# A change to a kernel

A Trainium2 kernel in raw Bass for eight cores. Each change is traced through the code before it is run; then its result is given, and at the end why.

## The inputs

From the reference program:

~~~python
D_MODEL = 1024
BATCH = 8
SEQ = 2048
DEPTH = 1
DEC_BATCH = 128
DEC_SEQ = 8
D_CONF = D_MODEL
CONF_K = 31
D_RNN = 5 * D_MODEL // 4
RNN_BLOCKS = 8
RNN_BLK = D_RNN // RNN_BLOCKS
RNN_K = 4
LRU_C = 8.0
D_FF = 3 * D_MODEL
FFN_K = 3
N_MOD = 6
EPS = 1e-6
IN_SPLITS = [D_CONF, 2 * D_CONF, 2 * D_CONF + D_RNN, 2 * D_CONF + 2 * D_RNN, 2 * D_CONF + 2 * D_RNN + D_MODEL]
D_IN = 2 * D_CONF + 2 * D_RNN + 2 * D_MODEL
def setup_inputs(seed: int = 0) -> dict:
    key = jax.random.key(seed)
    ks = jax.random.split(key, 40)
    f32 = jnp.float32
    nrm = lambda k, shape, scale: jax.random.normal(k, shape, f32) * scale
    L = DEPTH
    u_a = jax.random.uniform(ks[0], (L, D_RNN), f32, 0.9, 0.999)
    s = u_a ** (1.0 / LRU_C)
    lru_lambda = jnp.log(s / (1.0 - s))
    return {
        "x_prompt": nrm(ks[1], (BATCH, SEQ, D_MODEL), 1.0),
        "x_sample": nrm(ks[2], (DEC_BATCH, DEC_SEQ, D_MODEL), 1.0),
        "state_conf_conv": nrm(ks[3], (L, DEC_BATCH, CONF_K - 1, D_CONF), 0.5),
        "state_rnn_conv": nrm(ks[4], (L, DEC_BATCH, RNN_K - 1, D_RNN), 0.5),
        "state_rnn_h": nrm(ks[5], (L, DEC_BATCH, D_RNN), 0.5),
        "state_ffn_conv": nrm(ks[6], (L, DEC_BATCH, FFN_K - 1, 2 * D_FF), 0.5),
        "c_prompt": nrm(ks[7], (BATCH, D_MODEL), 1.0),
        "c_sample": nrm(ks[8], (DEC_BATCH, D_MODEL), 1.0),
        "w_ada": nrm(ks[9], (L, D_MODEL, N_MOD * D_MODEL), 0.5 * D_MODEL ** -0.5),
        "b_ada": nrm(ks[10], (L, N_MOD * D_MODEL), 0.02),
        "g_norm1": 1.0 + nrm(ks[11], (L, D_MODEL), 0.02),
        "w_in": nrm(ks[12], (L, D_MODEL, D_IN), D_MODEL ** -0.5),
        "w_conf_dw": nrm(ks[13], (L, CONF_K, D_CONF), CONF_K ** -0.5),
        "b_conf_dw": nrm(ks[14], (L, D_CONF), 0.02),
        "g_conf_ln": 1.0 + nrm(ks[15], (L, D_CONF), 0.02),
        "b_conf_ln": nrm(ks[16], (L, D_CONF), 0.02),
        "w_conf_out": nrm(ks[17], (L, D_CONF, D_MODEL), D_CONF ** -0.5),
        "w_rnn_conv": nrm(ks[18], (L, RNN_K, D_RNN), RNN_K ** -0.5),
        "b_rnn_conv": nrm(ks[19], (L, D_RNN), 0.02),
        "w_rg": nrm(ks[20], (L, RNN_BLOCKS, RNN_BLK, RNN_BLK), RNN_BLK ** -0.5),
        "b_rg": nrm(ks[21], (L, D_RNN), 0.02),
        "w_ig": nrm(ks[22], (L, RNN_BLOCKS, RNN_BLK, RNN_BLK), RNN_BLK ** -0.5),
        "b_ig": nrm(ks[23], (L, D_RNN), 0.02),
        "lru_lambda": lru_lambda,
        "w_rnn_out": nrm(ks[24], (L, D_RNN, D_MODEL), D_RNN ** -0.5),
        "w_out": nrm(ks[25], (L, D_MODEL, D_MODEL), D_MODEL ** -0.5),
        "g_norm2": 1.0 + nrm(ks[26], (L, D_MODEL), 0.02),
        "w_up": nrm(ks[27], (L, D_MODEL, 2 * D_FF), D_MODEL ** -0.5),
        "w_ffn_dw": nrm(ks[28], (L, FFN_K, 2 * D_FF), FFN_K ** -0.5),
        "b_ffn_dw": nrm(ks[29], (L, 2 * D_FF), 0.02),
        "w_down": nrm(ks[30], (L, D_FF, D_MODEL), D_FF ** -0.5),
        "g_final": 1.0 + nrm(ks[31], (D_MODEL,), 0.02),
    }
~~~

## The kernel

This version passes the check below. Parts that the changes do not touch are left out, as marked.

~~~python
import contextlib
import numpy as np
import concourse.bass as bass
import concourse.mybir as mybir
from concourse.bass_utils import run_bass_kernel_spmd
F32 = mybir.dt.float32
BF16 = mybir.dt.bfloat16
AF = mybir.ActivationFunctionType
ALU = mybir.AluOpType
NCORES = 8
D = 1024
T = 2048
NS = 16
TS = 8
DR = 1280
DFF = 3072
NPASS = 2
EPS = 1e-6
KC = 31
PVO = {}
_o = 0
for _n, _w in [("g1", 8), ("g2", 8), ("gf", 8), ("gln", 8), ("bln", 8),
# ... lines 23 to 26 left out
NPV = _o
STO = {}
# ... lines 29 to 33 left out
NST = _o
def gate_klist():
    out = []
    for j in range(10):
        lo, hi = 128 * j, 128 * j + 127
        g_lo, g_hi = lo // 160, hi // 160
        k_lo, k_hi = (160 * g_lo) // 128, (160 * g_hi + 159) // 128
        out.append(list(range(k_lo, k_hi + 1)))
    return out
KLIST = gate_klist()
PW = (896, 1152)
W = (1024, 1152)
CBASE = (0, 1024)
NCMAX = 1152
class Tile:
    def __init__(self, t, c0, cn, ns):
        self.t, self.c0, self.cn, self.ns = t, c0, cn, ns
        self.pn = cn - ns
    def of(self, buf, ch):
        return buf[:, ch, self.c0:self.c0 + self.cn]
NB = (4 + 112 + NS * 5, 4 + 144)
NV = (128, 144)
NW = (192, 144)
LTILES = ((0, 512), (512, 512)), ((0, 432), (432, 432), (864, 288))
TILES = ([Tile(0, 0, 512, 0), Tile(1, 512, 512, 128)], [Tile(t, 384 * t, 384, 0) for t in range(3)])
def by_phase(ap, n):
    return ap.rearrange("p (q n) -> p n q", n=n)
def by_sample(ap):
    return ap.rearrange("p (s t) -> p s t", t=TS)
class Counts:
    def __init__(self, known=None):
        self.known = known
        self.n = {}
        self.at_ = {}
        self.sems = {}
    def up(self, sem, *key):
        self.n[sem] = self.n.get(sem, 0) + 1
        self.at_[key] = (sem, self.n[sem])
        return 1
    def landed(self, sem, *key):
        self.n[sem] = self.n.get(sem, 0) + 16
        self.at_[key] = (sem, self.n[sem])
        return 16
    def also(self, key, *other):
        self.at_[other] = self.at_[key]
    def at(self, *key):
        if self.known is None:
            return self.sems["none"], 0
        sem, v = self.known[key]
        return self.sems[sem], v
class Gate:
    def __init__(self, e):
        self.e = e
        self.met = {}
    def wait_ge(self, sem, v):
        if v > self.met.get(sem.name, 0):
            self.met[sem.name] = v
            self.e.wait_ge(sem, v)
class Step:
    def __init__(self, kind, p, i=0, t=0):
        self.kind, self.p, self.i, self.t = kind, p, i, t
        self.w, self.ps, self.tb, self.stt = [], {}, {}, []
NWB, PF = 11, 9
NRX = 7
GD = 8
class Plan:
    def __init__(self):
# ... lines 101 to 111 left out
        for t in range(2):
            self.step("xn", 0, 0, t)
        self.sq(0, 1, 0)
        self.stat(0, 1, 0)
        for k in range(8):
            self.ada(8 + k)
            self.ada(k)
            if k > 0:
                self.nrm(0, 1, 0, k - 1)
            if k == 5:
                self.sq(0, 1, 1)
                self.stat(0, 1, 1)
        self.nrm(0, 1, 0, 7)
        for k in range(8):
# ... lines 126 to 128 left out
        self.step("conf in", 0)
        for p in range(NPASS):
            self.mix(p)
            self.ffn(p)
    def step(self, kind, p, i=0, t=0):
        s = Step(kind, p, i, t)
        self.steps.append(s)
        return s
    def slab(self, s, key, kc=8):
        if key not in self.slab_of:
            self.slab_of[key] = len(self.slabs)
            self.slabs.append((key[1:], kc))
        s.w.append(self.slab_of[key])
        self.last_use[self.slab_of[key]] = s
    def bank(self, s, key, n=1):
        s.ps[key] = self.npsum
        self.npsum += n
    def gt(self, s, key=0):
        s.tb[key] = self.ngt
        self.ngt += 1
    def ft(self, s, key=0):
        s.tb[key] = self.nft
        self.nft += 1
    def ht(self, s):
        s.tb[0] = self.nht
        self.nht += 1
    def sq(self, p, w, t):
        s = self.step("sq", p, w, t)
        s.before = self.sq_user
        self.sq_user = ("stat", p, w, t)
    def stat(self, p, w, t):
        s = self.step("stat", p, w, t)
        self.bank(s, 0)
        s.stt = [self.nst]
        self.nst += 1
        self.rstd[p, w, t] = s.stt[0]
    def ada(self, fc):
        s = self.step("ada", 0, fc)
        self.slab(s, (0, "w_ada", fc))
        self.bank(s, 0)
    def nrm(self, p, w, t, ch):
        s = self.step("nrm", p, ch, t)
        s.which = w
        s.stt = [self.rstd[p, w, t]]
        self.gt(s)
    def nrms(self, p, w):
        s = self.step("nrms", p, 0, 1)
        s.which = w
        s.stt = [self.rstd[p, w, 1]]
    def fin(self, p, t):
        for ch in range(8):
            self.step("fin", p, ch, t).stt = [self.rstd[p, 3, t]]
        self.step("store", p, 0, t)
    def proj(self, kind, p, i, key, kc=8):
        s = self.step(kind, p, i)
        self.slab(s, (p,) + key, kc)
        self.bank(s, 0, len(TILES[p]))
        return s
    def rx(self, p, j):
        s = self.proj("rx", p, j, ("w_in", 16 + j))
        self.ht(s)
        self.step("conv4", p, j).tb = s.tb
    def glu(self, p, ch):
        s = self.step("glu", p, ch)
        for n, key in (("g", 8 + ch), ("v", ch)):
            self.slab(s, (p, "w_in", key))
            self.bank(s, n, len(TILES[p]))
        self.ht(s)
    def mx(self, p, ch):
        for half in range(2):
            self.step("mx", p, ch, half)
    def conv(self, p, ch):
        for half in range(2):
            self.bank(self.step("conv", p, ch, half), 0, 2)
    def bounce(self, p, u, v):
        s = self.step("bounce", p)
        s.u, s.v = u, v
    def mga(self, p, f):
        self.proj("mga", p, f, ("w_in", 36 + f))
    def rnn(self, p, j):
        self.proj("rg", p, j, ("w_in", 26 + j))
        s = self.step("gates", p, j)
        for n, w in (("r", "w_rg"), ("i", "w_ig")):
            self.slab(s, (p, w, j), 3)
            self.bank(s, n, len(TILES[p]))
        self.step("sqrt", p, j)
    def lnsq(self, p, t):
        s = self.step("lnsq", p, 0, t)
        s.before = self.sq_user
        self.sq_user = ("ln stat", p, t)
    def lnstat(self, p, t):
        s = self.step("lnstat", p, 0, t)
        self.bank(s, "s")
        self.bank(s, "q")
    def mix(self, p):
        nt = len(TILES[p])
        self.nht = 0
        left = list(range(16, 40)) if p == 0 else []
        def adas(n):
            for _ in range(n):
                if left:
                    self.ada(left.pop(0))
        for j in range(3):
            self.rx(p, j)
            if p > 0 and j < len(TILES[p - 1]):
                self.stat(p - 1, 3, j)
                if j + 1 < len(TILES[p - 1]):
                    self.sq(p - 1, 3, j + 1)
                self.fin(p - 1, j)
            ch = j - (p > 0)
            if 0 <= ch < 2:
                self.step("halo", p, ch)
                self.glu(p, ch)
                self.bounce(p, ch, None)
        self.mx(p, 0)
        for j in range(9):
            if j < 6:
                self.step("halo", p, j + 2)
            self.rnn(p, j)
            if j < 8:
                self.conv(p, j)
            if j < 7:
                self.mx(p, j + 1)
            self.step("scan", p, j)
            if j < 6:
                self.glu(p, j + 2)
            if j < 8:
                self.bounce(p, j + 2 if j < 6 else None, j)
            if j < 7:
                self.rx(p, j + 3)
            if j == 8:
                self.mga(p, 4)
            adas(1)
        self.lnsq(p, 0)
        self.rnn(p, 9)
        self.lnstat(p, 0)
        self.lnsq(p, 1)
        self.mga(p, 5)
        self.lnstat(p, 1)
        self.mga(p, 6)
        if nt == 3:
            self.lnsq(p, 2)
            self.lnstat(p, 2)
        self.step("lnrstd", p)
        self.mga(p, 7)
        self.step("scan", p, 9)
        for ch in range(8):
            self.step("ln", p, ch)
            if ch % 2 == 0:
                self.mga(p, ch // 2)
        self.step("xload", p)
        for f in range(8):
            adas(2)
            self.proj("co", p, f, ("w_co", f))
            s = self.step("yb", p, f)
            self.slab(s, (p, "w_ro", f, 0), 5)
            self.slab(s, (p, "w_ro", f, 1), 5)
            self.slab(s, (p, "w_in", 44 + f))
            self.bank(s, "m", nt)
            self.bank(s, "y", nt)
            for t in range(nt):
                self.gt(s, t)
        for t in range(nt):
            for f in range(8):
                s = self.step("out", p, f, t)
                self.slab(s, (p, "w_out", f))
                self.bank(s, 0)
                if f == 1 and t > 0:
                    self.stat(p, 2, t - 1)
                if f >= 2 and t > 0:
                    self.nrm(p, 2, t - 1, f - 2)
            if t > 0:
                for ch in (6, 7):
                    self.nrm(p, 2, t - 1, ch)
            self.sq(p, 2, t)
    def up(self, p, n, v, t=None):
        s = self.step("up", p, 24 * v + n, t)
        self.slab(s, (p, "w_up", 24 * v + n))
        self.bank(s, 0, len(TILES[p]) if t is None else 1)
        if not t:
            self.ft(s)
            self.first[24 * v + n] = s.tb
        s.tb = self.first[24 * v + n]
        s.sl = 2 * (n % 2) + v
    def taps(self, p, n, v):
        s = self.step("taps", p, 24 * v + n)
        s.tb = self.first[24 * v + n]
        s.sl = 2 * (n % 2) + v
    def mul(self, p, n):
        s = self.step("mul", p, n)
        s.tb = {"g": self.first[n][0], "v": self.first[24 + n][0]}
    def down(self, p, q, f, t=None):
        s = self.step("down", p, f, t)
        s.q = q
        self.slab(s, (p, "w_dn", q, f))
        self.bank(s, 0, len(TILES[p]) if t is None else 1)
    def ffn(self, p):
        nt = len(TILES[p])
        self.nft = 0
        self.first = {}
        for t in range(nt):
            for n in (0, 1):
                for v in (0, 1):
                    self.up(p, n, v, t)
            if t == 0:
                self.stat(p, 2, nt - 1)
                if p == 0:
                    self.nrms(p, 2)
                for ch in range(8):
                    self.nrm(p, 2, nt - 1, ch)
        self.taps(p, 0, 0)
        self.taps(p, 0, 1)
        self.taps(p, 1, 0)
        self.mul(p, 0)
        self.taps(p, 1, 1)
        left = list(range(40, 48)) if p == 0 else []
        for n in range(2, 24):
            self.up(p, n, 0)
            self.taps(p, n, 0)
            self.mul(p, n - 1)
            self.up(p, n, 1)
            self.taps(p, n, 1)
            if left:
                self.ada(left.pop(0))
            if n >= 9:
                self.down(p, (n - 9) // 8, (n - 9) % 8)
            if p + 1 < NPASS and n == 17:
                self.step("xn", p + 1, 0, 0)
            if p + 1 < NPASS and n == 22:
                self.sq(p + 1, 1, 0)
            if p + 1 < NPASS and n == 23:
                self.stat(p + 1, 1, 0)
        self.mul(p, 23)
        self.down(p, 1, 7)
        if p + 1 < NPASS:
            nn = len(TILES[p + 1])
            for t in range(1, nn):
                self.step("xn", p + 1, 0, t)
            for ch in range(8):
                self.nrm(p + 1, 1, 0, ch)
            for f in range(8):
                self.down(p, 2, f)
                if f >= 4 and f - 3 < nn:
                    self.sq(p + 1, 1, f - 3)
                if f >= 5 and f - 4 < nn:
                    self.stat(p + 1, 1, f - 4)
                    for ch in range(8):
                        self.nrm(p + 1, 1, f - 4, ch)
            self.sq(p, 3, 0)
        else:
            for t in range(nt):
                for f in range(8):
                    self.down(p, 2, f, t)
                    if f == 1 and t > 0:
                        self.stat(p, 3, t - 1)
                        self.fin(p, t - 1)
                self.sq(p, 3, t)
            self.stat(p, 3, nt - 1)
            self.fin(p, nt - 1)
class Part:
    def __init__(self, ps, c0, cn, t, sh, s=False):
        self.ps, self.c0, self.cn, self.t, self.sh, self.s = ps, c0, cn, t, sh, s
    def of(self, buf):
        return self.sh(buf[:, self.c0:self.c0 + self.cn])
def build_program(nc, dram, known):
    plan = Plan()
    C = Counts(known)
    top = [16640]
    def alloc(name, shape, dt, at=None):
        nb = int(np.prod(shape[1:])) * (4 if dt == F32 else 2)
        nb = (nb + 63) // 64 * 64
        if at is None:
            at = top[0]
            top[0] += nb
        assert at + nb <= 229376, (name, at + nb)
        ends[name] = at + nb
        return nc.alloc_sbuf_tensor_at(name, list(shape), dt, offset=at).ap()
    ends = {}
    PV = alloc("PV", [128, NPV], F32)
    CNEG = alloc("CNEG", [128, 20], F32)
    HB = alloc("HB", [128, 20], F32)
    HBA = alloc("HBA", [128, 8], F32)
    MSKF = alloc("MSKF", [128, 128], F32)
    CTs = alloc("CTs", [128, 8, 17], F32)
    MSK = alloc("MSK", [128, 128], BF16)
    ONES = alloc("ONES", [128, 128], BF16)
    CTb = alloc("CTb", [128, 8, 17], BF16)
    MOD = alloc("MOD", [128, 48, 17], F32)
    ST = alloc("ST", [128, NST], F32)
    CSN = alloc("CSN", [128, 8, NS * TS], BF16)
    UH = alloc("UH", [128, 8, 32], BF16)
    WT = alloc("WT", [128, 64, 40], BF16)
    RXH = alloc("RXH", [128, 10, 3], BF16)
    UPH = alloc("UPH", [128, 48, 2], BF16)
    HCAR = alloc("HCAR", [128, 10], F32)
    FX = alloc("FX", [128, 16], F32)
    FG = alloc("FG", [128, NS * TS], F32)
    EPSB = alloc("EPSB", [128, 1], F32)
    H = alloc("H", [128, 8, NCMAX], BF16)
    WB = alloc("WB", [128, NWB, 8 * 128], BF16)
    vat = top[0]
    STAT = [alloc("STAT%d" % i, [128, 512], F32) for i in range(4)]
    V8 = [alloc("V8%d" % i, [128, 8, 144], BF16, at=vat + 2304 * i) for i in range(3)]
    gat = top[0]
    GT = [alloc("GT%d" % i, [128, 512], F32) for i in range(4)]
    uat = top[0]
    SQ = alloc("SQ", [128, 8, 512], BF16)
    xat = top[0]
    X = alloc("X", [128, 8, NCMAX], F32)
    yat = top[0]
    YA = alloc("YA", [128, 8, NCMAX], BF16)
    rat = top[0]
    top[0] = xat
    BT = [[alloc("B%s%d" % (n, i), [128, NCMAX], F32) for n in ("R", "I", "A")] for i in range(2)]
    MX = [alloc("MX0", [128, 20, 128], BF16), alloc("MX1", [128, 20, 128], BF16, at=gat)]
    U8 = [alloc("U80", [128, 8, 196], BF16, at=uat), alloc("U81", [128, 8, 196], BF16, at=uat + 3136), alloc("U82", [128, 8, 196], BF16)]
    LT = [alloc("LT%d" % i, [128, NCMAX], F32, at=xat + 6 * 4 * NCMAX + 4 * NCMAX * i) for i in range(2)]
    assert top[0] <= yat and ends["LT1"] <= yat
    top[0] = yat
    FT = [alloc("FT%d" % i, [128, NCMAX], F32) for i in range(4)]
    top[0] = rat
    UC = alloc("UC", [128, 8, 8 * NB[0]], BF16)
    RX = alloc("RX", [128, NRX, 3 + PW[1]], BF16)
# ... lines 452 to 454 left out
    MEAN = alloc("MEAN", [128, NCMAX], F32, at=mat)
    RSTD = alloc("RSTD", [128, NCMAX], F32, at=mat + 4 * NCMAX)
    assert mat + 8 * NCMAX <= rat + 2 * 8 * 8 * NB[0] + NRX * 2 * (3 + PW[1])
    HG = alloc("HG", [128, 10, NCMAX], BF16)
    CSB = alloc("CSB", [128, 8, NS * 32], BF16, at=hat + 6 * 2 * NCMAX)
    top[0] = rat
    GV = alloc("GV", [128, 24, NCMAX], BF16)
    UPB = alloc("UPB", [128, 4, 2 + PW[1]], BF16)
    FS = alloc("FS", [128, 8, NS * TS], F32, at=rat + 20 * 2 * NCMAX)
    XN = [[alloc("XN00", [128, 8, 512], F32, at=yat), alloc("XN01", [128, 8, 512], F32, at=rat)],
          [alloc("XN10", [128, 8, 384], F32, at=rat), alloc("XN11", [128, 8, 384], F32, at=rat + 12288),
           alloc("XN12", [128, 8, 384], F32, at=yat)]]
    PS = nc.alloc_psum_tensor("psb", [128, 8 * 512], F32).ap()
    def pv(name, i, w=1):
        o = PVO[name] + i
        return PV[:, o:o + w]
    def st(name):
        o, w = STO[name]
        return ST[:, o:o + w]
    def ps1(n, cn):
        return PS[:, (n % 8) * 512:(n % 8) * 512 + cn]
    same = lambda a: a
    def runs(p, n0):
# ... lines 478 to 493 left out
        return out
    def cut(p, part):
        if p > 0 or part.c0 + part.cn <= PW[0]:
            return [part]
        n = PW[0] - part.c0
        return [Part(part.ps[:, 0:n], part.c0, n, part.t, same),
                Part(by_sample(part.ps[:, n:n + NS * TS]), PW[0], NS * TS, part.t, by_sample, True)]
    def parts(p, n0):
        return [c for r in runs(p, n0) for c in cut(p, r)]
    def flat(p):
        a = [Part(None, 0, PW[p], len(TILES[p]) - 1, same)]
        if p == 0:
            a.append(Part(None, PW[0], NS * TS, 1, by_sample, True))
        return a
    def one(p, t, n):
        tl = TILES[p][t]
        return Part(ps1(n, tl.cn), tl.c0, tl.cn, t, same)
    def windows(buf2, h, part, j):
        if part.s:
            o = h + PW[0]
            return buf2[:, o:o + NS * (h + TS)].rearrange("p (s w) -> p s w", w=h + TS)[:, :, j:j + TS]
        return part.sh(buf2[:, part.c0 + j:part.c0 + j + part.cn])
    def hist_s(buf2, h, j, n):
        o = h + PW[0]
        return buf2[:, o:o + NS * (h + TS)].rearrange("p (s w) -> p s w", w=h + TS)[:, :, j:j + n]
    def old(p, ch):
        return UC[:, ch, 0:8 * NB[p]].rearrange("p (q n) -> p q n", n=NB[p])[:, :, 0:4]
    def final(p, ch):
        n = PW[p] // 8
        return UC[:, ch, 0:8 * NB[p]].rearrange("p (q n) -> p q n", n=NB[p])[:, :, n:n + 4]
    def samples(ch):
        return UC[:, ch, 0:8 * NB[0]].rearrange("p (q n) -> p q n", n=NB[0])[:, :, 116:196].rearrange("p q (s w) -> p q s w", w=5)
    def mod_s(sec, ch):
        return MOD[:, sec * 8 + ch, 0:16].unsqueeze(2).to_broadcast([128, NS, TS])
    def mod_p(sec, ch):
        return MOD[:, sec * 8 + ch, 16:17]
    def wsrc(m):
        key, kc = plan.slabs[m]
        return dram[key[0]][key[1]] if len(key) == 2 else dram[key[0]][key[1], key[2]]
    def wb(m):
        return WB[:, m % NWB, :].rearrange("p (k f) -> p k f", f=128)
    SEMS = ["none", "consts", "fs_in", "rs_in", "h_in", "cs_in", "wt_in", "cs_old", "cs_new", "st_out", "x_in", "xn_in0", "xn_in1", "xn_in2",
# ... lines 536 to 542 left out
    def pe_program(e):
        g = Gate(e)
        def bank(n):
            if n >= 8:
                g.wait_ge(*C.at("bank free", n - 8))
        def proj(s, sem, name, unit, ks, rhs, ready, ts=None):
            p = s.p
            n = unit
            for tl in (TILES[p] if ts is None else ts):
                bank(n)
                for x, (m, k) in enumerate(ks):
                    g.wait_ge(*C.at("slab in", m))
                    ready(x, tl)
                    mm = e.matmul(ps1(n, tl.cn), lhsT=wb(m)[:, k, :], rhs=rhs(x, tl), start=x == 0, stop=x == len(ks) - 1)
                mm.then_inc(C.sems[sem], C.up(sem, name, p, s.i, tl.t))
                n += 1
            for m, k in ks:
                if plan.last_use[m] is s:
                    C.also((name, p, s.i, tl.t), "slab", m)
        def k8(m):
            return [(m, k) for k in range(8)]
        def h_ready(p, which):
            def ready(k, tl):
                g.wait_ge(*C.at("H", p, which, k, tl.t))
                if tl.ns:
                    g.wait_ge(*C.at("H s", p, which))
            return ready
        h_of = lambda k, tl: tl.of(H, k)
        g.wait_ge(*C.at("ONES"))
        for s in plan.steps:
            p, i, kind = s.p, s.i, s.kind
            if kind == "stat":
                n = s.ps[0]
                tl = TILES[p][s.t]
                bank(n)
                for ch in range(8):
                    g.wait_ge(*C.at("SQ", p, i, s.t, ch))
                    mm = e.matmul(ps1(n, tl.cn), lhsT=ONES, rhs=SQ[:, ch, 0:tl.cn], start=ch == 0, stop=ch == 7)
                mm.then_inc(C.sems["pe_stats"], C.up("pe_stats", "stat", p, i, s.t))
            elif kind == "ada":
                n = s.ps[0]
                m = s.w[0]
# ... lines 585 to 587 left out
                for k in range(8):
                    mm = e.matmul(ps1(n, 17), lhsT=wb(m)[:, k, :], rhs=CTb[:, k, :], start=k == 0, stop=k == 7)
                mm.then_inc(C.sems["pe_mod"], C.up("pe_mod", "ada", i))
                C.also(("ada", i), "slab", m)
            elif kind == "rx":
                proj(s, "pe_rnn", "rx", s.ps[0], k8(s.w[0]), h_of, h_ready(p, 1))
# ... lines 594 to 616 left out
            elif kind == "lnstat":
                c0, cn = LTILES[p][s.t]
                ns, nq = s.ps["s"], s.ps["q"]
                bank(ns)
                bank(nq)
                for ch in range(8):
                    g.wait_ge(*C.at("VC", p, ch))
                    mm = e.matmul(ps1(ns, cn), lhsT=ONES, rhs=UC[:, ch, c0:c0 + cn], start=ch == 0, stop=ch == 7)
                mm.then_inc(C.sems["pe_ln"], C.up("pe_ln", "ln sum", p, s.t))
                for ch in range(8):
                    g.wait_ge(*C.at("ln sq", p, s.t, ch))
                    mm = e.matmul(ps1(nq, cn), lhsT=ONES, rhs=SQ[:, ch, 0:cn], start=ch == 0, stop=ch == 7)
                mm.then_inc(C.sems["pe_ln"], C.up("pe_ln", "ln stat", p, s.t))
            elif kind == "mga":
                proj(s, "pe_merge", "mga", s.ps[0], k8(s.w[0]), h_of, h_ready(p, 1))
            elif kind == "co":
                proj(s, "pe_merge", "co", s.ps[0], k8(s.w[0]), lambda k, tl: tl.of(UC, k), lambda k, tl: g.wait_ge(*C.at("ln", p, k)),
                     [Tile(t, c0, cn, 0) for t, (c0, cn) in enumerate(LTILES[p])])
            elif kind == "yb":
                proj(s, "pe_merge", "mgb", s.ps["m"], k8(s.w[2]), h_of, h_ready(p, 1))
# ... lines 637 to 646 left out
    def act_program(e):
        g = Gate(e)
        def ft(p, n):
            if n >= 4:
                g.wait_ge(*C.at("FT read", p, n - 4))
            return FT[n % 4]
        def ht(p, n):
            if n >= 2:
                g.wait_ge(*C.at("HT read", p, n - 2))
            return FT[n % 2]
        def free(s, key, p, name, t=None):
            for x in range(len(TILES[p]) if t is None else 1):
                C.also(name, "bank free", s.ps[key] + x)
# ... lines 660 to 664 left out
        for s in plan.steps:
            p, i, kind = s.p, s.i, s.kind
            if kind == "sq":
                tl = TILES[p][s.t]
                if s.before is not None:
                    g.wait_ge(*C.at(*s.before))
                for ch in range(8):
# ... lines 672 to 677 left out
                    e.activation(out=SQ[:, ch, 0:tl.cn], in_=src, func=AF.Square).then_inc(C.sems["act_norm"], C.up("act_norm", "SQ", p, i, s.t, ch))
            elif kind == "stat":
                n = s.stt[0]
                cn = TILES[p][s.t].cn
                rs = STAT[n % 4][:, 0:cn]
                g.wait_ge(*C.at("stat", p, i, s.t))
                g.wait_ge(*C.at("eps"))
                if n >= 4:
# ... lines 686 to 690 left out
            elif kind == "nrm":
# ... lines 692 to 694 left out
                g.wait_ge(*C.at("mod", (0 if s.which == 1 else 24) + i))
                e.activation(out=H[:, i, tl.c0:tl.c0 + tl.pn], in_=GT[n % 4][:, 0:tl.pn], func=AF.Identity, bias=mod_p(0 if s.which == 1 else 3, i), scale=1.0).then_inc(
                    C.sems["act_norm"], C.up("act_norm", "GT read", n))
                C.also(("GT read", n), "H", p, s.which, i, s.t)
            elif kind == "ada":
                g.wait_ge(*C.at("ada", i))
                if i // 8 == 2:
                    g.wait_ge(*C.at("HBA"))
# ... lines 703 to 722 left out
            elif kind == "rg":
                if p == 0 and i >= 6:
                    g.wait_ge(*C.at("CSB read"))
                for c in runs(p, s.ps[0]):
# ... lines 727 to 729 left out
            elif kind == "gates":
                TR, TI, TA = BT[i % 2]
# ... lines 732 to 750 left out
            elif kind == "sqrt":
                TR = BT[i % 2][0]
# ... lines 753 to 761 left out
            elif kind == "lnstat":
                c0, cn = LTILES[p][s.t]
                g.wait_ge(*C.at("ln sum", p, s.t))
                g.wait_ge(*C.at("bx", p, 6))
                g.wait_ge(*C.at("RX saved", p, 6))
                e.activation(out=MEAN[:, c0:c0 + cn], in_=ps1(s.ps["s"], cn), func=AF.Identity, scale=1.0 / D).then_inc(
                    C.sems["act_ln"], C.up("act_ln", "bank free", s.ps["s"]))
                C.also(("bank free", s.ps["s"]), "mean", p, s.t)
# ... lines 770 to 815 left out
    def dve_program(e):
        g = Gate(e)
        def gt(n):
            if n >= 4:
                g.wait_ge(*C.at("GT read", n - 4))
            return GT[n % 4]
        fg = []
        def resid(s, sec, src, done):
            p, i = s.p, s.i
            for c in (parts(p, s.ps[0]) if s.t is None else cut(p, one(p, s.t, s.ps[0]))):
# ... lines 826 to 828 left out
                if c.s:
                    tb = by_sample(FG)
                    if fg:
                        g.wait_ge(*C.at(*fg.pop()))
                    e.tensor_tensor(out=tb, in0=c.ps, in1=mod_s(sec, i), op=ALU.mult).then_inc(C.sems["dve_res"], C.up("dve_res", "gated", p, done, i))
                    g.wait_ge(*C.at("gated", p, done, i))
# ... lines 835 to 858 left out
        for s in plan.steps:
            p, i, kind = s.p, s.i, s.kind
            if kind == "ada" and i // 8 in (1, 4):
                g.wait_ge(*C.at("mod", i))
                e.tensor_scalar(out=MOD[:, i, :], in0=MOD[:, i, :], scalar1=1.0, scalar2=pv("g1" if i // 8 == 1 else "g2", i % 8), op0=ALU.add, op1=ALU.mult).then_inc(
                    C.sems["dve_mod"], C.up("dve_mod", "mod scale", i))
            elif kind == "nrm":
# ... lines 866 to 872 left out
                g.wait_ge(*C.at("mod scale", sc * 8 + i))
                if s.which == 1 and p > 0:
                    g.wait_ge(*C.at("up", p - 1, 47, len(TILES[p - 1]) - 1))
                if s.which == 2:
                    g.wait_ge(*C.at("mgb", p, 7, len(TILES[p]) - 1))
                e.scalar_tensor_tensor(out=tb[:, 0:tl.pn], in0=src[:, 0:tl.pn], scalar=mod_p(sc, i), in1=rs[:, 0:tl.pn], op0=ALU.mult, op1=ALU.mult).then_inc(
                    C.sems["dve_norm"], C.up("dve_norm", "scaled", p, s.which, i, s.t))
                if i == 7 and not tl.ns:
                    C.also(("scaled", p, s.which, i, s.t), "STAT read", n)
                    if s.which == 1:
                        C.also(("scaled", p, s.which, i, s.t), "nrm read", p, s.t)
            elif kind == "nrms":
# ... lines 885 to 887 left out
                o = tl.pn
                src = XN[p][1][:, :, o:tl.cn] if s.which == 1 else X[:, :, tl.c0 + o:tl.c0 + tl.cn]
                g.wait_ge(*C.at("rstd", n))
                if s.which == 2:
# ... lines 892 to 901 left out
                g.wait_ge(*C.at("scaled s", p, s.which))
                e.tensor_tensor(out=H[:, :, tl.c0 + o:tl.c0 + tl.cn].rearrange("p c (s t) -> p c s t", t=TS), in0=fs,
                                in1=MOD[:, sh * 8:sh * 8 + 8, 0:16].unsqueeze(3).to_broadcast([128, 8, NS, TS]), op=ALU.add).then_inc(
                    C.sems["dve_norm"], C.up("dve_norm", "H s", p, s.which))
# ... lines 906 to 973 left out
            elif kind == "scan":
                TR, TI, TA = BT[i % 2]
# ... lines 976 to 982 left out
                o, _ = STO["h_s"]
                h0 = ST[:, o + i * 16:o + (i + 1) * 16]
                if p == 0:
                    a0 = by_sample(TA[:, PW[0]:w])[:, :, 0]
                    b0 = by_sample(TI[:, PW[0]:w])[:, :, 0]
                    g.wait_ge(*C.at("h in"))
                    g.wait_ge(*C.at("a", p, i))
                    e.tensor_tensor(out=FX, in0=a0, in1=h0, op=ALU.mult).then_inc(C.sems["dve_rnn"], C.up("dve_rnn", "FX", i))
                    g.wait_ge(*C.at("FX", i))
                    e.tensor_tensor(out=b0, in0=b0, in1=FX, op=ALU.add).then_inc(C.sems["dve_rnn"], C.up("dve_rnn", "b0", i))
# ... lines 993 to 1001 left out
                if p == 0:
                    e.tensor_copy(out=h0, in_=by_sample(TR[:, PW[0]:w])[:, :, TS - 1]).then_inc(C.sems["dve_rnn"], C.up("dve_rnn", "h_s", i))
                    e.tensor_copy(out=HCAR[:, i:i + 1], in_=TR[:, PW[p] - 1:PW[p]]).then_inc(C.sems["dve_rnn"], C.up("dve_rnn", "HCAR", p, i))
                else:
# ... lines 1006 to 1009 left out
            elif kind == "lnsq":
                c0, cn = LTILES[p][s.t]
                g.wait_ge(*C.at(*s.before))
                g.wait_ge(*C.at("conv", p, 7, 1))
                for ch in range(8):
                    g.wait_ge(*C.at("VC", p, ch))
                    e.tensor_tensor(out=SQ[:, ch, 0:cn], in0=UC[:, ch, c0:c0 + cn], in1=UC[:, ch, c0:c0 + cn], op=ALU.mult).then_inc(
                        C.sems["dve_ln"], C.up("dve_ln", "ln sq", p, s.t, ch))
            elif kind == "lnstat":
                c0, cn = LTILES[p][s.t]
                mean, var = MEAN[:, c0:c0 + cn], RSTD[:, c0:c0 + cn]
                g.wait_ge(*C.at("mean", p, s.t))
                e.tensor_tensor(out=var, in0=mean, in1=mean, op=ALU.mult).then_inc(C.sems["dve_ln"], C.up("dve_ln", "mean sq", p, s.t))
                g.wait_ge(*C.at("mean sq", p, s.t))
                g.wait_ge(*C.at("ln stat", p, s.t))
                n = s.ps["q"]
                e.scalar_tensor_tensor(out=var, in0=ps1(n, cn), scalar=1.0 / D, in1=var, op0=ALU.mult, op1=ALU.subtract).then_inc(
# ... lines 1027 to 1041 left out
            elif kind == "co":
                g.wait_ge(*C.at("gate a", p, i))
                for t, (c0, cn) in enumerate(LTILES[p]):
                    ya = YA[:, i, 0:W[p]].rearrange("p (n q) -> p q n", q=8)[:, c0 // NV[p]:(c0 + cn) // NV[p], :]
                    g.wait_ge(*C.at("co", p, i, t))
                    e.scalar_tensor_tensor(out=ya, in0=ya, scalar=1.0, in1=ps1(s.ps[0] + t, cn).rearrange("p (q n) -> p q n", n=NV[p]), op0=ALU.add, op1=ALU.mult).then_inc(
# ... lines 1048 to 1083 left out
            elif kind == "down":
                for x in (range(len(TILES[p])) if s.t is None else [s.t]):
                    g.wait_ge(*C.at("X%d" % s.q if s.q else "X", p, i, x))
                resid(s, 5, "down%d" % s.q, "X%d" % (s.q + 1))
            elif kind == "fin":
                tl = TILES[p][s.t]
                n = s.stt[0]
# ... lines 1091 to 1095 left out
    def pool_program(e):
        g = Gate(e)
        sent = [0]
        def loads(s):
            for m0 in s.w:
                while sent[0] < min(len(plan.slabs), m0 + PF):
                    m = sent[0]
                    sent[0] += 1
                    kc = plan.slabs[m][1]
                    if m >= NWB:
                        g.wait_ge(*C.at("slab", m - NWB))
                    e.dma_start(out=WB[:, m % NWB, 0:kc * 128], in_=wsrc(m)).then_inc(
                        C.sems["w_in%d" % (m % NWB)], C.landed("w_in%d" % (m % NWB), "slab in", m))
        for name, t in (("pv", PV), ("msk", MSKF), ("cT", CTs)):
            e.dma_start(out=t, in_=dram[name]).then_inc(C.sems["consts"], C.landed("consts", "consts in"))
        e.memset(ONES, 1.0).then_inc(C.sems["pool_pre"], C.up("pool_pre", "ONES"))
        e.memset(HCAR, 0.0).then_inc(C.sems["pool_pre"], C.up("pool_pre", "zero"))
        e.memset(EPSB, EPS).then_inc(C.sems["pool_pre"], C.up("pool_pre", "eps"))
        for s in plan.steps:
            p, i, kind = s.p, s.i, s.kind
            last = p == NPASS - 1
            loads(s)
            if kind == "conf in":
                e.dma_start(out=CSB, in_=dram["cs_in"]).then_inc(C.sems["cs_in"], C.landed("cs_in", "CSB"))
                e.dma_start(out=WT, in_=dram["wt"]).then_inc(C.sems["wt_in"], C.landed("wt_in", "WT"))
            elif kind == "halo":
                if p == 0:
# ... lines 1123 to 1128 left out
                else:
# ... lines 1130 to 1133 left out
                    e.tensor_copy(out=old(p, i), in_=UH[:, i, :].rearrange("p (q n) -> p q n", n=4)).then_inc(C.sems["pool_conf"], C.up("pool_conf", "UC halo", p, i))
            elif kind == "bounce" and s.u is not None:
                i = s.u
                g.wait_ge(*C.at("UC", p, i))
# ... lines 1138 to 1142 left out
                else:
                    o, _ = STO["conf_p"]
                    e.tensor_scalar(out=ST[:, o + i * 32:o + (i + 1) * 32].rearrange("p (q n) -> p q n", n=4), in0=final(p, i), scalar1=0.5, scalar2=None,
                                    op0=ALU.mult).then_inc(C.sems["pool_conf"], C.up("pool_conf", "conf saved", p, i))
                if p == 0 and i == 7:
                    g.wait_ge(*C.at("conf new", 7))
                    e.dma_start(out=dram["cs_new"], in_=CSN).then_inc(C.sems["cs_new"], C.landed("cs_new", "cs new"))
            elif kind == "glu":
                f = FT[s.tb[0] % 2]
                g.wait_ge(*C.at("glu", p, i))
                for c in flat(p):
                    fb = f[:, c.c0:c.c0 + c.cn].rearrange("p (n q) -> p n q", q=8)
                    u = by_phase(UC[:, i, 0:8 * NB[p]], NB[p])
                    if c.s:
# ... lines 1157 to 1179 left out
            elif kind == "conv4":
# ... lines 1181 to 1189 left out
                else:
                    o, _ = STO["rconv_p"]
                    e.tensor_copy(out=ST[:, o + i * 3:o + (i + 1) * 3], in_=RX[:, j, PW[p]:PW[p] + 3]).then_inc(C.sems["pool_rnn"], C.up("pool_rnn", "RX saved", p, i))
            elif kind == "up" and not s.t:
                n = i % 24
                o, _ = STO["ffn_s"]
# ... lines 1196 to 1222 left out
        for j in range(10):
            g.wait_ge(*C.at("h_s", j))
            g.wait_ge(*C.at("h_p", j))
            g.wait_ge(*C.at("RX saved", NPASS - 1, j))
            g.wait_ge(*C.at("RX saved s", 0, j))
        for ch in range(8):
            g.wait_ge(*C.at("conf saved", NPASS - 1, ch))
        for c in range(48):
            g.wait_ge(*C.at("UPB saved", NPASS - 1, c))
            g.wait_ge(*C.at("UPB saved s", 0, c))
        e.dma_start(out=dram["st"], in_=ST).then_inc(C.sems["st_out"], C.landed("st_out", "st out"))
        g.wait_ge(*C.at("cs new"))
        g.wait_ge(*C.at("st out"))
    def sp_program(e):
        g = Gate(e)
        for s in plan.steps:
            p, i, kind = s.p, s.i, s.kind
            if kind == "xn":
                tl = TILES[p][s.t]
                if p > 0 and s.t == 0:
                    g.wait_ge(*C.at("down0", p - 1, 7, len(TILES[p - 1]) - 1))
                if p > 0 and s.t == 1:
                    g.wait_ge(*C.at("GV", p - 1, 23))
                    g.wait_ge(*C.at("down1", p - 1, 7, len(TILES[p - 1]) - 1))
                c0 = CBASE[p] + tl.c0
                e.dma_start(out=XN[p][s.t], in_=dram["xT"][:, :, c0:c0 + tl.cn]).then_inc(
                    C.sems["xn_in%d" % s.t], C.landed("xn_in%d" % s.t, "XN", p, s.t))
            elif kind == "states":
                g.wait_ge(*C.at("ada", 7))
                for name, key in (("rs_in", "rconv_s"), ("h_in", "h_s"), ("fs_in", "ffn_s")):
                    e.dma_start(out=st(key), in_=dram[name]).then_inc(C.sems[name], C.landed(name, name[:-3] + " in"))
                e.dma_start(out=dram["cs_old"], in_=dram["cs_in"]).then_inc(C.sems["cs_old"], C.landed("cs_old", "cs old"))
            elif kind == "bounce":
                nb, nv = NB[p], NV[p]
                if s.u is not None:
                    g.wait_ge(*C.at("UC", p, s.u))
                    g.wait_ge(*C.at("UC halo", p, s.u))
                    e.dma_start(out=dram["u%d" % p][s.u].rearrange("g (c q) n -> (g c) (q n)", q=8), in_=UC[:, s.u, 0:8 * nb]).then_inc(
                        C.sems["u_out"], C.landed("u_out", "U out", p, s.u))
                if s.v is not None:
                    g.wait_ge(*C.at("V8", p, s.v, 1))
                    e.dma_start(out=dram["v%d" % p][s.v].rearrange("g c n -> c g n"), in_=V8[s.v % 3][:, :, 0:nv]).then_inc(
                        C.sems["v_out"], C.landed("v_out", "V out", p, s.v))
                if s.u is not None:
                    if s.u >= 3:
                        g.wait_ge(*C.at("conv", p, s.u - 3, 1))
                    else:
                        g.wait_ge(*C.at("stat", 0, 1, 1) if p == 0 else C.at("stat", p - 1, 3, len(TILES[p - 1]) - 1))
                        if p > 0:
                            for t in range(len(TILES[p - 1])):
                                g.wait_ge(*C.at("y out", p - 1, t))
                    g.wait_ge(*C.at("U out", p, s.u))
                    e.dma_start(out=U8[s.u % 3][:, :, 0:nb], in_=dram["u%d" % p][s.u].rearrange("g c n -> c g n")).then_inc(
                        C.sems["u_in"], C.landed("u_in", "U8", p, s.u))
                if s.v is not None:
                    g.wait_ge(*C.at("conf saved", p, s.v))
                    g.wait_ge(*C.at("V out", p, s.v))
                    e.dma_start(out=UC[:, s.v, 0:8 * nv], in_=dram["v%d" % p][s.v].rearrange("g (c q) n -> (g c) (q n)", q=8)).then_inc(
                        C.sems["v_in"], C.landed("v_in", "VC", p, s.v))
            elif kind == "xload":
                g.wait_ge(*C.at("HG", p, 9))
                g.wait_ge(*C.at("conv", p, 7, 1))
                g.wait_ge(*C.at("ln", p, 7))
                e.dma_start(out=X[:, :, 0:W[p]], in_=dram["xT"][:, :, CBASE[p]:CBASE[p] + W[p]]).then_inc(C.sems["x_in"], C.landed("x_in", "X in", p))
            elif kind == "store":
                tl = TILES[p][s.t]
                c0 = CBASE[p] + tl.c0
                g.wait_ge(*C.at("y", p, 7, s.t))
                e.dma_start(out=dram["yT"][:, :, c0:c0 + tl.cn], in_=X[:, :, tl.c0:tl.c0 + tl.cn]).then_inc(
                    C.sems["y_out%d" % s.t], C.landed("y_out%d" % s.t, "y out", p, s.t))
        for t in range(3):
            g.wait_ge(*C.at("y out", NPASS - 1, t))
        g.wait_ge(*C.at("cs old"))
    with contextlib.ExitStack() as stack:
        for name in SEMS:
            C.sems[name] = stack.enter_context(nc.semaphore(name))
        with nc.Block() as block:
            @block.tensor
            def _(e):
                pe_program(e)
            @block.scalar
            def _(e):
                act_program(e)
            @block.vector
            def _(e):
                dve_program(e)
            @block.gpsimd
            def _(e):
                pool_program(e)
            @block.sync
            def _(e):
                sp_program(e)
    return C.at_
def make_nc():
    nc = bass.Bass("TRN2", target_bir_lowering=False)
    dram = {}
    def din(name, shape):
        dram[name] = nc.dram_tensor(name, list(shape), F32, kind="ExternalInput").ap()
    din("xT", [128, 8, T + NS * TS])
    din("cT", [128, 8, 17])
    din("cs_in", [128, 8, NS * 32])
    din("wt", [128, 64, 40])
    din("rs_in", [128, 10 * NS * 3])
    din("h_in", [128, 10 * NS])
    din("fs_in", [128, 48 * NS * 2])
    din("pv", [128, NPV])
    din("msk", [128, 128])
    din("w_ada", [48, 128, 8 * 128])
    din("w_in", [52, 128, 8 * 128])
    din("w_co", [8, 128, 8 * 128])
    din("w_rg", [10, 128, 3 * 128])
    din("w_ig", [10, 128, 3 * 128])
    din("w_ro", [8, 2, 128, 5 * 128])
    din("w_out", [8, 128, 8 * 128])
    din("w_up", [48, 128, 8 * 128])
    din("w_dn", [3, 8, 128, 8 * 128])
    dram["yT"] = nc.dram_tensor("yT", [128, 8, T + NS * TS], F32, kind="ExternalOutput").ap()
    dram["st"] = nc.dram_tensor("st", [128, NST], F32, kind="ExternalOutput").ap()
    for i in range(NPASS):
        dram["u%d" % i] = nc.dram_tensor("u%d" % i, [8, 8, 128, NB[i]], BF16).ap()
        dram["v%d" % i] = nc.dram_tensor("v%d" % i, [8, 8, 128, NV[i]], BF16).ap()
    dram["cs_old"] = nc.dram_tensor("cs_old", [128, 8, NS * 32], F32, kind="ExternalOutput").ap()
    dram["cs_new"] = nc.dram_tensor("cs_new", [128, 8, NS * TS], F32, kind="ExternalOutput").ap()
    return nc, dram
_CACHE = {}
def get_nc():
    if "nc" not in _CACHE:
        nc, dram = make_nc()
        known = build_program(nc, dram, None)
        nc, dram = make_nc()
        build_program(nc, dram, known)
        _CACHE["nc"] = nc
    return _CACHE["nc"]
def fm(a, nch):
    a = np.asarray(a)
    lead = a.shape[:-1]
    a = a.reshape(lead + (nch, 128))
    nd = a.ndim
    perm = (nd - 1, nd - 2) + tuple(range(nd - 2))
    return np.ascontiguousarray(a.transpose(perm))
def slab(w, kc):
    K, Fd = w.shape
    a = w.reshape(kc, 128, Fd // 128, 128).transpose(2, 1, 0, 3)
    return np.ascontiguousarray(a).reshape(Fd // 128, 128, kc * 128)
def kernel(x_prompt, x_sample, state_conf_conv, state_rnn_conv, state_rnn_h, state_ffn_conv,
# ... lines 1368 to 1371 left out
    A = lambda v: np.asarray(v, dtype=f32)
    x_prompt, x_sample = A(x_prompt), A(x_sample)
    pvv = np.zeros((128, NPV), f32)
    def put(name, arr):
        w = arr.reshape(128, -1).shape[1]
        pvv[:, PVO[name]:PVO[name] + w] = arr.reshape(128, -1)
# ... lines 1378 to 1401 left out
    def gate_slab(wg):
        full = np.zeros((DR, DR), f32)
        for g in range(8):
            full[g * 160:(g + 1) * 160, g * 160:(g + 1) * 160] = wg[g]
        out = np.zeros((10, 128, 3, 128), f32)
        for j in range(10):
            for t, k in enumerate(KLIST[j]):
                out[j, :, t, :] = full[k * 128:(k + 1) * 128, j * 128:(j + 1) * 128]
        return out.reshape(10, 128, 3 * 128)
# ... lines 1411 to 1432 left out
    nc = get_nc()
    res = run_bass_kernel_spmd(nc, in_maps, core_ids=list(range(NCORES)))
    y_p = np.zeros((8, T, D), f32)
    y_s = np.zeros((128, TS, D), f32)
# ... lines 1437 to 1440 left out
    def unfm(a):
        nd = a.ndim
        perm = tuple(range(2, nd)) + (1, 0)
        b = a.transpose(perm)
        return b.reshape(b.shape[:-2] + (b.shape[-2] * 128,))
    for i in range(NCORES):
        r = res.results[i]
        yT = np.asarray(r["yT"]).reshape(128, 8, T + NS * TS)
        y_p[i] = unfm(np.concatenate([yT[:, :, 0:PW[0]], yT[:, :, W[0]:]], axis=2))
        y_s[NS * i:NS * (i + 1)] = unfm(yT[:, :, PW[0]:W[0]]).reshape(NS, TS, D)
        stv = np.asarray(r["st"]).reshape(128, NST)
        sec = lambda n, shp: stv[:, STO[n][0]:STO[n][0] + STO[n][1]].reshape((128,) + shp)
# ... lines 1453 to 1465 left out
~~~

## The check

Each version is built for the chip and then run in the instruction-level simulator with its race detector on. The run must end, and the outputs must be finite and agree with the reference within bounds. A version can fail by a data race, a semaphore race, a deadlock, NaN or inf, wrong values, a read of memory that it has not written, or a refusal by the build. The simulator fills memory that was never written with NaN and refuses most reads of bytes that still belong to an earlier tile.

## Change 1, to the kernel above

~~~diff
--- before.py
+++ after.py
@@ -178,6 +178,8 @@
     def fin(self, p, t):
         for ch in range(8):
             self.step("fin", p, ch, t).stt = [self.rstd[p, 3, t]]
+            if p == NPASS - 1 and t == len(TILES[p]) - 1 and ch % 2 == 1 and ch < 7:
+                self.step("store part", p, ch, t)
         self.step("store", p, 0, t)
     def proj(self, kind, p, i, key, kc=8):
         s = self.step(kind, p, i)
@@ -230,16 +232,19 @@
                     self.ada(left.pop(0))
         for j in range(3):
             self.rx(p, j)
-            if p > 0 and j < len(TILES[p - 1]):
-                self.stat(p - 1, 3, j)
-                if j + 1 < len(TILES[p - 1]):
-                    self.sq(p - 1, 3, j + 1)
-                self.fin(p - 1, j)
+            if p > 0 and 1 <= j <= len(TILES[p - 1]):
+                self.stat(p - 1, 3, j - 1)
+                if j < len(TILES[p - 1]):
+                    self.sq(p - 1, 3, j)
+                self.fin(p - 1, j - 1)
             ch = j - (p > 0)
             if 0 <= ch < 2:
                 self.step("halo", p, ch)
                 self.glu(p, ch)
-                self.bounce(p, ch, None)
+                if p > 0 and ch == 1:
+                    self.bounce(p, 0, None)
+                if p == 0 or ch > 0:
+                    self.bounce(p, ch, None)
         self.mx(p, 0)
         for j in range(9):
             if j < 6:
@@ -334,6 +339,8 @@
                 self.stat(p, 2, nt - 1)
                 if p == 0:
                     self.nrms(p, 2)
+                    for fc in range(40, 44):
+                        self.ada(fc)
                 for ch in range(8):
                     self.nrm(p, 2, nt - 1, ch)
         self.taps(p, 0, 0)
@@ -341,7 +348,7 @@
         self.taps(p, 1, 0)
         self.mul(p, 0)
         self.taps(p, 1, 1)
-        left = list(range(40, 48)) if p == 0 else []
+        left = list(range(44, 48)) if p == 0 else []
         for n in range(2, 24):
             self.up(p, n, 0)
             self.taps(p, n, 0)
@@ -1284,11 +1291,18 @@
                 g.wait_ge(*C.at("conv", p, 7, 1))
                 g.wait_ge(*C.at("ln", p, 7))
                 e.dma_start(out=X[:, :, 0:W[p]], in_=dram["xT"][:, :, CBASE[p]:CBASE[p] + W[p]]).then_inc(C.sems["x_in"], C.landed("x_in", "X in", p))
+            elif kind == "store part":
+                tl = TILES[p][s.t]
+                c0 = CBASE[p] + tl.c0
+                g.wait_ge(*C.at("y", p, i, s.t))
+                e.dma_start(out=dram["yT"][:, i - 1:i + 1, c0:c0 + tl.cn], in_=X[:, i - 1:i + 1, tl.c0:tl.c0 + tl.cn]).then_inc(
+                    C.sems["y_out%d" % s.t], C.landed("y_out%d" % s.t, "y out part", p, i, s.t))
             elif kind == "store":
                 tl = TILES[p][s.t]
                 c0 = CBASE[p] + tl.c0
+                h0 = 6 if p == NPASS - 1 and s.t == len(TILES[p]) - 1 else 0
                 g.wait_ge(*C.at("y", p, 7, s.t))
-                e.dma_start(out=dram["yT"][:, :, c0:c0 + tl.cn], in_=X[:, :, tl.c0:tl.c0 + tl.cn]).then_inc(
+                e.dma_start(out=dram["yT"][:, h0:8, c0:c0 + tl.cn], in_=X[:, h0:8, tl.c0:tl.c0 + tl.cn]).then_inc(
                     C.sems["y_out%d" % s.t], C.landed("y_out%d" % s.t, "y out", p, s.t))
         for t in range(3):
             g.wait_ge(*C.at("y out", NPASS - 1, t))
~~~

### Trace

1. The diff, hunk by hunk.
   - `fin`: for p=1, t=2 it adds "store part" steps after ch 1, 3, 5.
   - `mix`: `stat`/`sq`/`fin` of pass 0 move from j=0,1 to j=1,2. In pass 1, `bounce(1,0)` moves behind `glu(1,1)`. Touched: SQ, STAT, X, U8, PSUM bank numbers, y_out0/1, u_out, u_in.
   - `ffn`: `ada(40..43)` move into pass 0 between `nrms` and `nrm(0,2,1,ch)`; `left` shrinks to 44..47. Touched: WB slab numbers, banks, MOD.
   - `sp_program`: a "store part" branch with DMAs of two channels on y_out2; the last store takes channels 6:8.

2. Store coverage. Parts at i=1,3,5 move `i - 1:i + 1`, that is 0:2, 2:4, 4:6. The last store has p=1, s.t=2=len(TILES[1])-1, so `h0`=6 and it moves 6:8. All eight channels go out once. Every other store keeps h0=0. Source and destination are both [128, 2, 384] F32, issued from SP without cast or transpose, which the Trainium skill allows on that queue.

3. Is X final when a part reads it? `g.wait_ge(*C.at("y", p, i, s.t))` names the odd channel; the even one is covered if the `fin` instructions are counted in order on one queue. The old store waits for `"y", p, 7` alone and moves eight channels, so it needs the same order. The Trainium skill gives VectorE as a strict FIFO queue. The lines of `fin` that raise "y" are left out; a key per channel is implied by `"y", p, 7`. Later `fin` work writes other channels, so nothing overlaps the parts' reads.

4. Semaphore y_out2. Pass 0 has two tiles, so only pass 1 uses it: landings 16, 32, 48, then 64 for "y out",1,2. Four DMAs can be in flight on one semaphore, and the Trainium skill warns that an intermediate value then proves nothing about one DMA. The only wait is `C.at("y out", NPASS - 1, t)` = 64, the full total. No wait uses "y out part". Closed.

5. New step kind on other engines. Pool runs `loads(s)` with `s.w` empty, so nothing is sent. The printed programs select by kind, and no printed branch matches "store part".

6. `mix(1)` by hand.
   - j=0: rx0, conv4 0.
   - j=1: rx1, conv4 1, stat(0,3,0), sq(0,3,1), fin(0,0)+store, halo 0, glu 0.
   - j=2: rx2, conv4 2, stat(0,3,1), fin(0,1)+store, halo 1, glu 1, bounce 0, bounce 1.
   Both `fin` calls occur, since `1 <= j <= 2`. In pass 0 the condition `p > 0` is false, and bounce goes out at each ch as before.

7. Could SP lock up? For u<3 in pass 1, bounce waits `"stat", p - 1, 3, 1` and "y out" of (0,0) and (0,1). SP runs in order, so both stores must precede bounce 0. store(0,1) lies in j=2 ahead of glu 1 and bounce 0. With bounce 0 left in j=1 SP would wait for its own later store; the deferral avoids that.

8. SQ against U8. U80 and U81 lie at uat, over SQ. The U8 load waits for stat(0,3,1), after which SQ has no reader left from pass 0. The chain `before` keeps its order: sq(0,3,1) waits for stat(0,3,0). V8 lies over STAT; a conv needs U8, which waits for "y out", which follows the `fin` reads of STAT. U82 and BT lie over X, and the U8 loads again wait for both stores; the waits of `mx` and `gates` are left out, and those steps still follow both `fin` calls.

9. What now runs before fin(0,1)? glu 0 and halo 0. They write UC channel 0 at rat (formerly GV and XN10) and an FT slot at yat (formerly XN12). Did the old position of stat(0,3,1) protect these? The GV readers are the down matmuls, ahead of rx0 on PE; MATMULs complete in program order by the Trainium skill. Pool reaches halo 0 after conv4 0, behind rx0. So the cover comes through rx, not fin. Some halo and glu lines are left out.

10. HT slots: rx0=0, rx1=1, glu0=2, rx2=3, glu1=4, the same order as before, so `"HT read", p, n - 2` pairs the same steps. Bank numbers are given in plan order and each use waits for "bank free" n-8; ACT follows the same plan, so moved stats renumber consistently.

11. Deferred bounce on Pool and the semaphores. Bounce 0 saves final(1,0) of UC channel 0; glu 1 writes channel 1, and the VC load waits "conf saved". On SP the u_out sequence remains 0 then 1, with bounce 0's "U out" awaited before bounce 1's output DMA. u_in also keeps U8 0 then U8 1. The old sequence on SP had no u_in wait between them, and the changed one adds no increment or earlier target.

12. `ada` 40..43 and the slabs. Let B be the slab of up(0,0,0). u0..u3 are B..B+3, last used at t=1; the adas are B+4..B+7. At u3 Pool sends below B+3+9, so m=B+11 waits for slab B, freed only by up t=1 on PE. Pool stalls there. Does PE need Pool before that? Adas need B+4..B+7, sent by the u0 step (through B+8). up t=1 uses B..B+3, already loaded. So PE advances.

13. After the stall: ada 40 sends B+12 on slab B+1, ada 41 B+13 on B+2, ada 42 B+14 on B+3, ada 43 B+15 on B+4, freed by ada 40's matmuls. All are freed by PE work independent of these loads. For n=2, slab B+8 sends B+16 on B+5. No cycle. The slot of B+11 is B's, written only after its t=1 use.

14. Banks there: u0..u3 take four, stat one, adas four; the ninth waits u0's bank, freed by ACT's earlier up. ACT runs ada before nrm(0,2,1,ch), and PE reaches ada after stat, which needs only SQ. No circle between ACT and PE.

15. MOD section 5: `ada` 40..43 earlier, 44..47 at n=2..5; the first down is at n=9. All of 40..47 are still made once, before their use in the plan. The wait lines in `resid` are left out, but the keys are unchanged.

16. Weighing: no fault followed from the moved work. The riskiest new access is the U8 load over SQ and X after the delayed `fin`; `C.at("stat", p - 1, 3, ...)` with the "y out" waits, now behind store(0,1) on SP, closes it. The slab stall at u3 closes through PE's own progress. The expected outcome is a pass; the remaining doubt lies in left-out waits of halo, glu and mx.

Verdict before the run: it passes the check (chance of passing: 82 in 100).

### Result

The version passed the check. It also gave the right result on a Trainium2 chip.

## Why change 1 passed

A near version deadlocked:

~~~text
DeadlockException: Deadlock detected!
simulate(): machine quiescent with 5 timeline(s) still parked — deadlock:
  Core 0: PE waits for PL, PL waits for PE.
  Core 0: PE is stuck at I-2708 (EventSemaphore, just before kernel.py:590): w_in1 (Sem155) is 224 and must be >= 240. PL I-13535 (DMACopy, kernel.py:1108) would add 16, but comes 1 instruction after I-13534, where PL is stuck; 22 more instructions would add to it.
  Core 0: PL is stuck at I-13534 (EventSemaphore, just before kernel.py:1108): pe_up (Sem124) is 4 and must be >= 5. PE I-2734 (Matmult, kernel.py:557) would add 1, but comes 26 instructions after I-2708, where PE is stuck; 235 more instructions would add to it.
[cut]
~~~

From that version to this one:

~~~diff
--- before.py
+++ after.py
@@ -242,5 +242,8 @@
                 self.step("halo", p, ch)
                 self.glu(p, ch)
-                self.bounce(p, ch, None)
+                if p > 0 and ch == 1:
+                    self.bounce(p, 0, None)
+                if p == 0 or ch > 0:
+                    self.bounce(p, ch, None)
         self.mx(p, 0)
         for j in range(9):
@@ -337,5 +340,5 @@
                 if p == 0:
                     self.nrms(p, 2)
-                    for fc in range(40, 48):
+                    for fc in range(40, 44):
                         self.ada(fc)
                 for ch in range(8):
@@ -346,4 +349,5 @@
         self.mul(p, 0)
         self.taps(p, 1, 1)
+        left = list(range(44, 48)) if p == 0 else []
         for n in range(2, 24):
             self.up(p, n, 0)
@@ -352,4 +356,6 @@
             self.up(p, n, 1)
             self.taps(p, n, 1)
+            if left:
+                self.ada(left.pop(0))
             if n >= 9:
                 self.down(p, (n - 9) // 8, (n - 9) % 8)
~~~

The tightest place is the weight ring: `NWB` is 11 slots, and Pool loads slab m only after `g.wait_ge(*C.at("slab", m - NWB))`. Call the slab of the first `up` of pass 0 B. The four `up` steps of t=0 use B to B+3, but `last_use` puts the release of these slabs at their t=1 steps, which stand behind the adas on PE. So PE may consume at most B+10 before that point.

With `range(40, 44)` the adas take B+4 to B+7. Pool stalls on B+11 at the fourth `up`, yet everything PE needs is already sent, so PE reaches t=1 and frees B. B+11 is first used by the `up` of n=3.

The near version's `range(40, 48)` took B+4 to B+11. Its message fits the last of these: `w_in1` at 224, wanted 240, is the 15th load of slot 1, slab 155. Pass 0 has 40+52+20+8+16+8 = 144 slabs before `ffn`, so B = 144 and B+11 = 155. Pool waited for `pe_up` 5, which is the first t=1 `up`, behind the ada on PE. Rule: code and message.

The first near hunk bears on another deadlock, likely and not run: SP's `bounce` of channel 0 would wait for "y out" of a store that SP issues later.

The trace in hindsight. The forecast was right. Step 12 decided it: it placed the Pool stall at B+11, showed that slab B is released only by the t=1 `up`, and found that the four adas need only B+4 to B+7. That is the near version's deadlock, avoided. Step 7 rightly described the SP self-wait that deferring `bounce` prevents. Step 9's list was incomplete: by step 6's own order, rx2 and conv4 2 also run before fin(0,1) now, though they too stand behind rx0. 

Steps 3, 8, 9 and 15 leaned partly on left-out lines (`fin`, `mx`, `gates`, `halo`, `glu`, `resid`). The passing run settles those doubts for this check.

To carry over. When steps that consume ring slots are moved between the first and the last use of earlier slabs, count the slabs the consumer needs before that last use: with `NWB` slots, needing the slab `NWB` places on deadlocks.
